# A change to a kernel

A Trainium2 kernel in Tile for eight cores. Each change is traced through the code before it is run; then its result is given, and at the end why.

## The inputs

From the reference program:

~~~python
D_MODEL = 2048
BATCH = 1
SEQ = 256
DEPTH = 2
CHUNK = 64
N_EVEN = (DEPTH + 1) // 2
N_ODD = DEPTH // 2
POOL_WIDTH = D_MODEL // 2
POOL_WINDOWS = (2, 4, 8, 16)
POOL_GROUP = POOL_WIDTH // len(POOL_WINDOWS)
GLA_HEADS = 4
GLA_DV = (D_MODEL // 2) // GLA_HEADS
GLA_DK = GLA_DV // 2
GLA_GATE_RANK = 16
GLA_TAU = 16.0
OFF_Q = POOL_WIDTH
OFF_K = OFF_Q + GLA_HEADS * GLA_DK
OFF_V = OFF_K + GLA_HEADS * GLA_DK
OFF_R = OFF_V + GLA_HEADS * GLA_DV
OFF_LR = OFF_R + GLA_HEADS * GLA_DV
P_AB = OFF_LR + GLA_GATE_RANK
MIX_AB = POOL_WIDTH + GLA_HEADS * GLA_DV
ATT_HEADS = 16
ATT_HEAD_DIM = D_MODEL // ATT_HEADS
ATT_PAST_CHUNKS = 8
REL_CLIP = 256
FFN_DIM = 5504
CONV_WIDTH = 3
ALPHA = (2.0 * DEPTH) ** 0.25
BETA = (8.0 * DEPTH) ** -0.25
LN_EPS = 1e-5
kernel_name = "hybrid_pool_gla_chunkattn_deepnorm_adaln"
_drawn_inputs = setup_float32
def setup_float32(seed: int = 0) -> dict:
    key = jax.random.key(0)
    ks = jax.random.split(key, 20)
    D = D_MODEL
    def nrm(k, shape, scale):
        return jax.random.normal(k, shape, jnp.float32) * scale
    return {
        "x": nrm(ks[0], (BATCH, SEQ, D), 1.0),
        "c": nrm(ks[1], (BATCH, D), 1.0),
        "w_ada": nrm(ks[2], (DEPTH, D, 6 * D), 0.2 * D ** -0.5),
        "b_ada": nrm(ks[3], (DEPTH, 6 * D), 0.01),
        "ln_g": 1.0 + nrm(ks[4], (DEPTH, 2, D), 0.02),
        "ln_b": nrm(ks[5], (DEPTH, 2, D), 0.02),
        "w_in_ab": nrm(ks[6], (N_EVEN, D, P_AB), D ** -0.5),
        "w_gate_lr": nrm(ks[7], (N_EVEN, GLA_GATE_RANK, GLA_HEADS * GLA_DK), GLA_GATE_RANK ** -0.5),
        "b_gate": nrm(ks[8], (N_EVEN, GLA_HEADS * GLA_DK), 0.1),
        "gla_norm_g": 1.0 + nrm(ks[9], (N_EVEN, GLA_HEADS * GLA_DV), 0.02),
        "w_pool": nrm(ks[10], (N_EVEN, len(POOL_WINDOWS), POOL_GROUP, POOL_GROUP), POOL_GROUP ** -0.5),
        "pool_scale": 1.0 + nrm(ks[11], (N_EVEN, POOL_WIDTH), 0.02),
        "w_out_ab": nrm(ks[12], (N_EVEN, MIX_AB, D), BETA * MIX_AB ** -0.5),
        "w_qkv": nrm(ks[13], (N_ODD, D, 3 * D), D ** -0.5),
        "rel_bias": nrm(ks[14], (N_ODD, ATT_HEADS, 2 * REL_CLIP + 1), 0.5),
        "w_o": nrm(ks[15], (N_ODD, D, D), BETA * D ** -0.5),
        "w_up": nrm(ks[16], (DEPTH, D, 2 * FFN_DIM), D ** -0.5),
        "conv_w": nrm(ks[17], (DEPTH, CONV_WIDTH, FFN_DIM), CONV_WIDTH ** -0.5),
        "conv_b": nrm(ks[18], (DEPTH, FFN_DIM), 0.02),
        "w_down": nrm(ks[19], (DEPTH, FFN_DIM, D), BETA * FFN_DIM ** -0.5),
    }
def setup_float32(seed=0):
    import zlib
    import numpy as np
    out = dict(_drawn_inputs(seed))
    spreads = {}
    factors = {'b_ada': 5.477,
     'w_gate_lr': 3.425,
     'b_gate': 8.0,
     'gla_norm_g': 8.0,
     'pool_scale': 8.0,
     'conv_b': 8.0}
    for name, (base, spread) in spreads.items():
        noise = np.random.default_rng([zlib.crc32(name.encode()), seed]).standard_normal(out[name].shape)
        drawn = base * np.exp(spread * noise) if base else spread * noise
        out[name] = __import__('jax').numpy.asarray(drawn.astype(out[name].dtype))
    for name, factor in factors.items():
        out[name] = (out[name] * factor).astype(out[name].dtype)
    return out
def setup_inputs():
    return {k: jnp.asarray(v).astype(jnp.bfloat16) for k, v in setup_float32(0).items()}
~~~

## The kernel

This version passes the check below.

~~~python
import numpy as np
import ml_dtypes
from concourse import mybir
import concourse.bass as bass
F32 = mybir.dt.float32
BF = mybir.dt.bfloat16
I32 = mybir.dt.int32
AF = mybir.ActivationFunctionType
OP = mybir.AluOpType
AX = mybir.AxisListType
ET = mybir.EngineType
CORES = ("core_a", "core_b", "hbm")
GROUPS = [list(range(8))]
ALPHA = 4.0 ** 0.25
EPS = 1e-5
NT = 16
T = 128
OWN = 16
WINDOWS = (2, 4, 8, 16)
def input_shard_spec():
    return {
        "c": (None, CORES),
        "w_ada": (None, CORES, None),
        "w_down": (None, CORES, None),
        "conv_w": (None, None, CORES),
        "conv_b": (None, CORES),
        "w_o": (None, CORES, None),
        "rel_bias": (None, CORES, None),
    }
def _tables():
    ident = np.eye(128, dtype=np.float32)
    anti = ident[::-1].copy()
    j = np.arange(128)[:, None]
    i = np.arange(128)[None, :]
    gmask = ((j // 64 == i // 64) & (j <= i)).astype(np.float32)
    base = np.concatenate([ident, anti, gmask], axis=1)
    pools = []
    cnts = []
    for w in WINDOWS:
        s_src = np.arange(256)[:, None]
        s_dst = np.arange(256)[None, :]
        cnt = np.minimum(np.arange(1, 257), w).astype(np.float32)
        m = ((s_src <= s_dst) & (s_src > s_dst - w)).astype(np.float32)
        m = m - (s_src == s_dst) * cnt[None, :]
        pools.append(np.concatenate([m[:128, :128], m[:128, 128:], m[128:, 128:]], axis=1))
        cnts.append((1.0 / cnt)[None, :])
    return base.astype(ml_dtypes.bfloat16), np.stack(pools).astype(ml_dtypes.bfloat16), np.stack(cnts).astype(np.float32)
def kernel(tc, ins, outs):
    nc = tc.nc
    base_np, pool_np, cnt_np = _tables()
    base_d = nc.inline_tensor(base_np, name="tbl_base")
    pool_d = nc.inline_tensor(pool_np, name="tbl_pool")
    cnt_d = nc.inline_tensor(cnt_np, name="tbl_cnt")
    pid = nc.partition_id()
    out = outs[0]
    from contextlib import ExitStack
    with ExitStack() as es:
        W = es.enter_context(tc.sbuf_pool(name="wts", bufs=1))
        WA = es.enter_context(tc.sbuf_pool(name="wada", bufs=12))
        C = es.enter_context(tc.sbuf_pool(name="consts", bufs=1))
        A = es.enter_context(tc.sbuf_pool(name="acts", bufs=2))
        PM = es.enter_context(tc.psum_pool(name="pmm", bufs=3))
        PA = es.enter_context(tc.psum_pool(name="paux", bufs=2))
        PL = es.enter_context(tc.psum_pool(name="pln", bufs=2))
        PD = es.enter_context(tc.psum_pool(name="pada", bufs=1))
        base = C.tile([128, 384], BF, name="base")
        pmat = C.tile([128, 384], BF, name="pmat")
        icnt = C.tile([128, 256], F32, name="icnt")
        ccol = C.tile([128, 2], BF, name="ccol")
        early = W.tile([128, 3, 4096], BF, name="early", tag="wd")
        xnat = early[:, 0, :].rearrange("p (g d) -> p g d", g=2)
        xT = early[:, 1, :].rearrange("p (t k) -> p t k", t=16)
        u0 = early[:, 2, :].rearrange("p (t k) -> p t k", t=16)
        vst = [C.tile([128, 128], BF, name="vst%d" % i) for i in range(5)]
        wg = C.tile([16, 128], BF, name="wg")
        wpool = C.tile([128, 2, 128], BF, name="wpool")
        bT = C.tile([128, 2, 2, 128], BF, name="bT")
        ident = base[:, 0:128]
        anti = base[:, 128:256]
        gmask = base[:, 256:384]
        yr_ = [C.tile([128, 8, 256], BF, name="yr%d" % g) for g in range(2)]
        ug_ = [C.tile([128, 8, 256], BF, name="ug%d" % g) for g in range(2)]
        ae_ = [C.tile([128, 8, n], F32, name="ae%d" % i) for i, n in enumerate((48, 48, 32))]
        cc = es.enter_context(tc.collective(replica_groups=GROUPS, shared_outs=[x_[:] for x_ in yr_ + ug_ + ae_], sems=23))
        es.enter_context(tc.manual_schedule(engines={ET.PE, ET.DVE, ET.Activation, ET.Pool, ET.SP}))
        nsem = [0]
        def xchg(dst, src, **kw):
            sem = cc.sems[nsem[0]]
            nsem[0] += 1
            inc = cc.remote_dma_broadcast_einops(dst, src, remote_sem=sem, **kw)
            cc.wait_inc(sem, inc, acquire=[dst])
        q2 = nc.scalar
        q2.dma_start(out=ccol[:], in_=ins["c"].rearrange("o (p k) -> p (o k)", k=2))
        q2.dma_start(out=base[:], in_=base_d[:, :])
        q2.dma_start(out=vst[1][0:96, :], in_=ins["b_ada"][0].rearrange("(r f) -> r f", f=128))
        q2.dma_start(out=vst[4][0:1, :], in_=ins["gla_norm_g"][0:1, bass.ds(pid * 128, 128)])
        q2.dma_start(out=vst[4][1:2, :], in_=ins["pool_scale"][0:1, bass.ds(pid * 128, 128)])
        q2.dma_start(out=vst[4][2:3, :], in_=ins["b_gate"][0:1, bass.ds((pid // 2) * 128, 128)])
        q1 = nc.sync
        small = [
            lambda: q1.dma_start(out=wg[:], in_=ins["w_gate_lr"][0][:, bass.ds((pid // 2) * 128, 128)]),
            lambda: q1.dma_start(out=pmat[:], in_=pool_d[:, :, :].rearrange("w a b -> (w a) b")[bass.ds((pid // 2) * 128, 128), :]),
            lambda: q1.dma_start(out=icnt[:], in_=cnt_d[:, :, :].rearrange("w o s -> (w o) s")[bass.ds(pid // 2, 1), :].broadcast_to([128, 256])),
            lambda: q1.dma_start(out=wpool[:], in_=ins["w_pool"][0].rearrange("g (k c) d -> c (g k) d", c=128)[:, bass.ds((pid // 2) * 2, 2), bass.ds((pid % 2) * 128, 128)]),
        ]
        def late_loads():
            q = nc.gpsimd
            q.dma_start(out=vst[0][0:64, :], in_=ins["ln_g"].rearrange("l i (t f) -> (l i t) f", f=128))
            q.dma_start(out=vst[0][64:128, :], in_=ins["ln_b"].rearrange("l i (t f) -> (l i t) f", f=128))
            q.dma_start(out=vst[2][0:96, :], in_=ins["b_ada"][1].rearrange("(r f) -> r f", f=128))
            q.dma_start(out=vst[3][0:24, 0:112], in_=ins["conv_w"][:, :, 0:448].rearrange("l i (r f) -> (l i) r f", f=112))
            q.dma_start(out=vst[3][24:36, 0:120], in_=ins["conv_w"][:, :, 448:688].rearrange("l i (r f) -> (l i) r f", f=120))
            q.dma_start(out=vst[3][36:44, 0:112], in_=ins["conv_b"][:, 0:448].rearrange("l (r f) -> l r f", f=112))
            q.dma_start(out=vst[3][44:48, 0:120], in_=ins["conv_b"][:, 448:688].rearrange("l (r f) -> l r f", f=120))
            for h in range(2):
                for k in range(2):
                    a = ins["rel_bias"][0, h, 129 + 128 * k:129 + 128 * k + 128]
                    ap = bass.AP(tensor=a.tensor, offset=a.offset, ap=[[1, 128], [1, 128]])
                    q.dma_start(out=bT[:, h, k, :], in_=ap)
        hist = []
        def wload(out_, in_, us, lim=3.3):
            i = nc.sync.dma_start(out=out_, in_=in_)
            tot = us
            for j in range(len(hist) - 1, -1, -1):
                tot += hist[j][1]
                if tot > lim:
                    tc.add_manual_dep(i.ins, hist[j][0].ins.name, mybir.DependencyInfo(mybir.DependencyClass.Sync, mybir.DependencyReason.DATA), reason="pace")
                    break
            hist.append((i, us))
        wq = nc.sync
        wada = ins["w_ada"]
        w_in = ins["w_in_ab"][0].rearrange("(k p) n -> p k n", p=128)
        wi = W.tile([128, 16, 912], BF, name="wi", tag="mixa")
        wo_ = W.tile([128, 2, 2048], BF, name="wo_", tag="mixb")
        def load_win():
            p2 = pid // 2
            cols = [
                (896, None, 16),
                (768, p2 * 128 + 1536, 128),
                (640, p2 * 128 + 1024, 128),
                (512, pid * 128 + 3072, 128),
                (0, p2 * 256 + 2048, 256),
                (256, p2 * 256, 256),
            ]
            for dst, off, n in cols:
                for k0 in ((0, 8) if n > 16 else (0,)):
                    kn = 8 if n > 16 else 16
                    s = w_in[:, k0:k0 + kn, bass.ds(off, n)] if off is not None else w_in[:, k0:k0 + kn, 4096:4112]
                    wload(wi[:, k0:k0 + kn, dst:dst + n], s, 1.5 if n > 16 else 0.9, 4.6)
                    if small:
                        small.pop(0)()
        def load_wout():
            w = ins["w_out_ab"][0]
            for k in range(2):
                for h in range(2):
                    wload(wo_[:, k, h * 1024:(h + 1) * 1024], w[bass.ds(pid * 128 + k * 1024, 128), h * 1024:(h + 1) * 1024], 0.8)
        JC = ((0, 336), (336, 352))
        JT = ((0, 112), (112, 112), (224, 112), (336, 112), (448, 120), (568, 120))
        def load_up(l):
            wu = ins["w_up"][l].rearrange("(k p) n -> p k n", p=128)
            ts = []
            for ci, (c0, cn) in enumerate(JC):
                g_ = W.tile([128, 16, cn], BF, name="wug%d%d" % (l, ci), tag="wug%d" % ci)
                a_ = W.tile([128, 16, cn], BF, name="wua%d%d" % (l, ci), tag="wua%d" % ci)
                for t_, off in ((g_, 5504 + c0), (a_, c0)):
                    for k0 in (0, 4, 8, 12):
                        wload(t_[:, k0:k0 + 4, :], wu[:, k0:k0 + 4, bass.ds(pid * 688 + off, cn)], 1.05)
                ts.append((g_, a_))
            return ts
        def load_down(l):
            wd = W.tile([128, 6, 2048], BF, name="wd%d" % l, tag="wd")
            w = ins["w_down"][l]
            for q in range(4):
                cs = slice(q * 512, (q + 1) * 512)
                for j in (0, 2):
                    wload(wd[0:112, j:j + 2, cs], w[j * 112:(j + 2) * 112, cs].rearrange("(j p) f -> p j f", p=112), 0.73)
                wload(wd[0:120, 4:6, cs], w[448:688, cs].rearrange("(j p) f -> p j f", p=120), 0.78)
            return wd
        wqk = W.tile([128, 16, 768], BF, name="wqk", tag="mixa")
        wo2 = W.tile([128, 2, 2048], BF, name="wo2", tag="mixb")
        def load_qkv():
            w = ins["w_qkv"][0].rearrange("(k p) n -> p k n", p=128)
            for i in (1, 0, 2):
                for k0 in (0, 4, 8, 12):
                    wload(wqk[:, k0:k0 + 4, i * 256:(i + 1) * 256], w[:, k0:k0 + 4, bass.ds(pid * 256 + i * 2048, 256)], 0.8)
            for k in range(2):
                for h in range(2):
                    wload(wo2[:, k, h * 1024:(h + 1) * 1024], ins["w_o"][0][k * 128:(k + 1) * 128, h * 1024:(h + 1) * 1024], 0.8)
        ones = C.tile([128, 128], F32, name="ones")
        nc.vector.memset(ones[:], 1.0 / 2048.0)
        one1 = C.tile([128, 1], F32, name="one1")
        nc.vector.memset(one1[:], 1.0)
        epst = C.tile([128, 1], F32, name="epst")
        nc.vector.memset(epst[:], EPS)
        cmask = C.tile([128, 256], F32, name="cmask")
        nc.vector.memset(cmask[:], 1.0)
        for i in range(4):
            nc.vector.memset(cmask[:, 64 * i:64 * i + 1], 0.0)
        ce = C.tile([128, 2], F32, name="ce")
        nc.scalar.activation(ce[:], ccol[:], AF.Tanh, scale=0.5)
        nc.vector.tensor_scalar(ce[:], ce[:], 0.5, 0.5, op0=OP.mult, op1=OP.add)
        cond = C.tile([128, 2], BF, name="cond")
        nc.vector.tensor_tensor(cond[:], ccol[:], ce[:], OP.mult)
        modT = [C.tile([128, 96], F32, name="mod%d" % l) for l in range(2)]
        vT = [C.tile([128, 128], F32, name="vT%d" % i) for i in range(5)]
        vA_ = C.tile([128, 128], F32, name="vTalpha")
        pd_all = PD.tile([128, 448], F32, name="adaps", tag="ada")
        ada_ps = pd_all[:, 0:192].rearrange("p (l c) -> p l c", l=2)
        ada_w = {}
        def warm(n):
            for _ in range(n):
                nc.tensor.matmul(pd_all[:, 192:448], ident, base[:, 0:256], start=True, stop=True)
        def vec_t(i, rows, cols=128):
            ps = PA.tile([128, 128], BF, name="vtp", tag="aux")
            nc.tensor.transpose(ps[0:cols, 0:rows], vst[i][0:rows, 0:cols], ident[0:rows, 0:rows])
            if i in (1, 4):
                nc.vector.tensor_copy(vT[i][0:cols, 0:rows], ps[0:cols, 0:rows])
            else:
                nc.scalar.copy(vT[i][0:cols, 0:rows], ps[0:cols, 0:rows])
        def ada_load(l, v):
            for h in range(4):
                t = WA.tile([128, 2, 512], BF, name="wa")
                c0 = v * 2048 + h * 512
                wload(t[:], wada[l].rearrange("(p k) f -> p k f", k=2)[:, :, c0:c0 + 512], 0.8)
                ada_w[(l, v, h)] = t
        def ada_mm(l, v):
            for h in range(4):
                wt = ada_w.pop((l, v, h))
                for t in range(4):
                    c = v * 16 + h * 4 + t
                    for k in range(2):
                        nc.tensor.matmul(ada_ps[:, l, c:c + 1], wt[:, k, t * 128:(t + 1) * 128], cond[:, k:k + 1], start=(k == 0), stop=(k == 1))
        ngath = [0]
        def ada_gather(*parts):
            i = ngath[0]
            ngath[0] += 1
            every = ae_[i % 3]
            n = sum(v1 - v0 for _, v0, v1 in parts) * 16
            mine = A.tile([128, n], F32, name="am%d" % i, tag="am", bufs=1)
            o = 0
            for l, v0, v1 in parts:
                w = (v1 - v0) * 16
                nc.scalar.copy(mine[:, o:o + w], ada_ps[:, l, v0 * 16:v1 * 16])
                o += w
            xchg(every[:, :, 0:n], mine[:], repeat="R p f -> S p R f")
            def finish():
                o = 0
                for l, v0, v1 in parts:
                    w = (v1 - v0) * 16
                    m = modT[l][:, v0 * 16:v1 * 16]
                    nc.vector.tensor_reduce(m, every[:, :, o:o + w].rearrange("p r c -> p c r"), axis=AX.X, op=OP.add)
                    nc.vector.tensor_tensor(m, m, vT[1 + l][:, v0 * 16:v1 * 16], OP.add)
                    o += w
            return finish
        def mod(l, v):
            return modT[l][:, v * 16:(v + 1) * 16]
        def lng(l, i, tab=None):
            tab = vT[0] if tab is None else tab
            return tab[:, (l * 2 + i) * 16:(l * 2 + i + 1) * 16]
        def lnb(l, i, tab=None):
            tab = vT[0] if tab is None else tab
            return tab[:, 64 + (l * 2 + i) * 16:64 + (l * 2 + i + 1) * 16]
        def cvw(l, i, j, m):
            if i < 3:
                r = (l * 3 + i) * 4 + j if j < 4 else 24 + (l * 3 + i) * 2 + j - 4
            else:
                r = 36 + l * 4 + j if j < 4 else 44 + l * 2 + j - 4
            return vT[3][0:m, r:r + 1]
        gng = C.tile([128, 1], F32, name="gng")[:]
        psc = vT[4][:, 1:2]
        bgt = vT[4][:, 2:3]
        coef = {}
        def make_coef(l, i):
            if (l, i) == (1, 1):
                return
            ml, s_, c_ = (l, 3, 4) if i == 0 else (l + 1, 0, 1)
            sp = C.tile([128, 16], F32, name="sp%d%d" % (l, i))
            nc.vector.tensor_scalar(sp[:], mod(ml, c_), 1.0, None, op0=OP.add)
            ca = C.tile([128, 16], F32, name="ca%d%d" % (l, i))
            cb = C.tile([128, 16], F32, name="cb%d%d" % (l, i))
            nc.vector.tensor_tensor(ca[:], lng(l, i), sp[:], OP.mult)
            nc.vector.tensor_tensor(cb[:], lnb(l, i), sp[:], OP.mult)
            nc.vector.tensor_tensor(cb[:], cb[:], mod(ml, s_), OP.add)
            coef[(l, i)] = (ca, cb)
        gates = {}
        def make_gate(l, i):
            gp = C.tile([128, 16], F32, name="gp%d%d" % (l, i))
            nc.vector.tensor_scalar(gp[:], mod(l, 2 if i == 0 else 5), 1.0, None, op0=OP.add)
            gates[(l, i)] = gp
        def bc(ap):
            return ap.unsqueeze(2).broadcast_to([128, 16, OWN])
        def bck(ap):
            return ap.unsqueeze(1).broadcast_to([128, 16, OWN])
        def quad(lhs, rhs_list, yp, tq, on_act=False):
            ps = PM.tile([128, 4, 128], F32, name="pj", tag="mm")
            for i in range(4):
                t = tq * 4 + i
                for k, r in enumerate(rhs_list):
                    nc.tensor.matmul(ps[:, i, :], lhs(k, t), r, start=(k == 0), stop=(k == len(rhs_list) - 1))
            o = yp[:, :, tq * 4:tq * 4 + 4, :].rearrange("p s t k -> p t s k")
            i_ = ps[:].rearrange("p t (s k) -> p t s k", s=8)
            if tq % 2 == 0 and not on_act:
                nc.vector.tensor_copy(o, i_)
            else:
                nc.scalar.copy(o, i_)
        def new_yp():
            return A.tile([128, 8, 16, OWN], BF, name="yp", tag="yp")
        def send(g, yp, t0=0, t1=16):
            xchg(yr_[g][:, :, t0 * OWN:t1 * OWN], yp[:, :, t0:t1, :].rearrange("p s t k -> p s (t k)"), rearrange="R p S f -> S p R f")
        def project(lhs, rhs_list, g, hook=None):
            yp = new_yp()
            for tq in range(4):
                quad(lhs, rhs_list, yp, tq, hook is not None)
                if hook is not None:
                    hook(tq)
            send(g, yp)
        xres = [None, None]
        u_of = [None, None]
        FINE = "fine"
        def rsqrt_steps(y, rs, tn, between=None):
            nc.vector.tensor_scalar(y.bitcast(I32), rs.bitcast(I32), -0.5, 1597466888.0, op0=OP.mult, op1=OP.add)
            yield
            for it, c in enumerate((1.5008789, 1.5000006)):
                nc.vector.tensor_tensor(tn, y, y, OP.mult)
                if it == 0 and between is not None:
                    between()
                yield
                nc.vector.scalar_tensor_tensor(tn, tn, -0.5, rs, op0=OP.mult, op1=OP.mult)
                yield
                nc.vector.scalar_tensor_tensor(y, tn, c, y, op0=OP.add, op1=OP.mult)
                yield
        def rsqrt(*a):
            for _ in rsqrt_steps(*a):
                pass
        def ln(l, i, g, nh=1):
            yr = yr_[g]
            ys = PL.tile([128, 16, OWN], F32, name="ys", tag="ln")
            gp = gates[(l, i)]
            v = A.tile([128, 16, OWN], F32, name="v", tag="v", bufs=2)
            sq = A.tile([128, 16, OWN], F32, name="sq", tag="sq", bufs=1)
            st = A.tile([128, nh, 2, OWN], F32, name="st", tag="st%d" % nh, bufs=2)
            w = 16 // nh
            for h in range(nh):
                ts = slice(h * w, (h + 1) * w)
                for r in range(8):
                    nc.tensor.matmul(ys[:, ts, :].rearrange("p t k -> p (t k)"), ident, yr[:, r, h * w * OWN:(h + 1) * w * OWN], start=(r == 0), stop=(r == 7))
                nc.vector.tensor_tensor(v[:, ts, :], ys[:, ts, :], gp[:, ts].unsqueeze(2).broadcast_to([128, w, OWN]), OP.mult)
                nc.vector.tensor_tensor(v[:, ts, :], v[:, ts, :], xres[g][:, ts, :], OP.add)
                nc.scalar.activation(sq[:, ts, :], v[:, ts, :], AF.Square)
                nc.vector.tensor_reduce(st[:, h, 0, :], v[:, ts, :].rearrange("p t k -> p k t"), axis=AX.X, op=OP.add)
                nc.vector.tensor_reduce(st[:, h, 1, :], sq[:, ts, :].rearrange("p t k -> p k t"), axis=AX.X, op=OP.add)
                yield
            mp = PL.tile([128, 2, OWN], F32, name="mp", tag="ln")
            for h in range(nh):
                nc.tensor.matmul(mp[:].rearrange("p a k -> p (a k)"), ones[:], st[:, h, :, :].rearrange("p a k -> p (a k)"), start=(h == 0), stop=(h == nh - 1))
            mm = A.tile([128, 2, OWN], F32, name="mm", tag="mmv")
            nc.vector.tensor_copy(mm[:], mp[:])
            rs = A.tile([128, OWN], F32, name="rs", tag="rs")
            nc.vector.scalar_tensor_tensor(rs[:], mm[:, 0, :], -1.0, mm[:, 0, :], op0=OP.mult, op1=OP.mult)
            yield FINE
            xm = A.tile([128, 16, OWN], F32, name="xm", tag="xm", bufs=2)
            nc.vector.tensor_tensor(xm[:], v[:], bck(mm[:, 0, :]), OP.subtract)
            nc.vector.tensor_tensor(rs[:], mm[:, 1, :], rs[:], OP.add)
            yield FINE
            nc.vector.tensor_scalar(rs[:], rs[:], 0.0, EPS, op0=OP.max, op1=OP.add)
            yield FINE
            y = A.tile([128, OWN], F32, name="y", tag="y")
            tn = A.tile([128, OWN], F32, name="tn", tag="tn")
            last = (l, i) == (1, 1)
            ca, cb = (lng(l, i), lnb(l, i)) if last else (coef[(l, i)][0][:], coef[(l, i)][1][:])
            tmp = A.tile([128, 16, OWN], F32, name="tmpu", tag="tmpu", bufs=1)
            for _ in rsqrt_steps(y[:], rs[:], tn[:], lambda: nc.vector.tensor_tensor(tmp[:], xm[:], bc(ca), OP.mult)):
                yield FINE
            nc.vector.tensor_tensor(tmp[:], tmp[:], bck(y[:]), OP.mult)
            if not last:
                us = A.tile([128, 16, OWN], BF, name="us", tag="us", bufs=2)
                nc.vector.tensor_tensor(us[:], tmp[:], bc(cb), OP.add)
                ug = ug_[g]
                xchg(ug[:], us[:].rearrange("p t k -> p (t k)"), repeat="R p f -> S p R f")
                u_of[g] = lambda t: ug[:, :, t * OWN:(t + 1) * OWN]
                yield
                xr = A.tile([128, 16, OWN], F32, name="xr%d" % g, tag="xr%d" % g, bufs=1)
                nc.vector.tensor_tensor(xm[:], xm[:], bck(y[:]), OP.mult)
                nc.vector.tensor_tensor(xr[:], xm[:], bc(lng(l, i, vA_)), OP.mult)
                nc.vector.tensor_tensor(xr[:], xr[:], bc(lnb(l, i, vA_)), OP.add)
                xres[g] = xr
                return
            xf = A.tile([128, 2, OWN, 8], BF, name="xf", tag="us", bufs=2)
            for h in range(2):
                nc.vector.tensor_tensor(xf[:, h, :, :].rearrange("p k q -> p q k"), tmp[:].rearrange("p (q h) k -> p h q k", h=2)[:, h], cb.rearrange("p (q h) -> p h q", h=2)[:, h].unsqueeze(2).broadcast_to([128, 8, OWN]), OP.add)
            yield
            fo = PA.tile([128, 2, 128], BF, name="fo", tag="aux")
            for h in range(2):
                nc.tensor.transpose(fo[:, h, :], xf[:, h, :, :].rearrange("p k q -> p (k q)"), ident)
            xo = A.tile([128, 2, 128], BF, name="xo", tag="vn")
            nc.vector.tensor_copy(xo[:], fo[:])
            xe = ug_[g]
            xchg(xe[:], xo[:].rearrange("p h f -> p (h f)"), repeat="R p f -> S p R f")
            oa = out[0, g * 128:g * 128 + 128, :]
            o_ap = bass.AP(tensor=oa.tensor, offset=oa.offset, ap=[[256, 128], [16 * 2048, 8], [1, 256]])
            nc.sync.dma_start(out=o_ap, in_=xe[:])
        def go(gen, n=1):
            for _ in range(n):
                while next(gen, None) is FINE:
                    pass
        def weave(*gens):
            live = list(gens)
            while live:
                for g_ in list(live):
                    if next(g_, None) is not FINE:
                        live.remove(g_)
        DK = 128 ** -0.5
        def mixer0(u0, hookB):
            def u(k, g=None):
                return u0[:, k, :] if g is None else u0[:, k, g * 128:(g + 1) * 128]
            lp = PA.tile([16, 256], F32, name="lp", tag="aux")
            for k in range(16):
                nc.tensor.matmul(lp[:], wi[:, k, 896:912], u(k), start=(k == 0), stop=(k == 15))
            lrT = A.tile([16, 256], BF, name="lrT", tag="lrT", bufs=1)
            nc.vector.tensor_copy(lrT[:], lp[:])
            kq = PM.tile([128, 2, 256], F32, name="kq", tag="mm")
            gps = PA.tile([128, 256], F32, name="gps", tag="aux")
            for i, c0 in ((0, 768), (1, 640)):
                for k in range(16):
                    nc.tensor.matmul(kq[:, i, :], wi[:, k, c0:c0 + 128], u(k), start=(k == 0), stop=(k == 15))
                if i == 0:
                    nc.tensor.matmul(gps[:], wg[:], lrT[:], start=True, stop=True)
            vec_t(4, 3)
            nc.vector.tensor_scalar(gng, vT[4][:, 0:1], 0.5, None, op0=OP.mult)
            ab = A.tile([128, 256], F32, name="ab", tag="sq", bufs=1)
            nc.scalar.activation(ab[:], gps[:], AF.Abs, bias=bgt)
            nc.scalar.activation(ab[:], ab[:], AF.Exp, scale=-1.0)
            nc.scalar.activation(ab[:], ab[:], AF.Ln, bias=one1[:])
            la = A.tile([128, 256], F32, name="la", tag="tmpu", bufs=1)
            nc.vector.tensor_scalar(la[:], gps[:], bgt, 0.0, op0=OP.add, op1=OP.min)
            nc.vector.tensor_tensor(la[:], la[:], ab[:], OP.subtract)
            bcum = A.tile([128, 256], F32, name="bcum", tag="v", bufs=2)
            nc.vector.tensor_tensor_scan(bcum[:], cmask[:], la[:], 0.0, op0=OP.mult, op1=OP.add)
            eb = A.tile([128, 256], F32, name="eb", tag="eb", bufs=1)
            enb = A.tile([128, 256], F32, name="enb", tag="xm", bufs=2)
            nc.scalar.activation(eb[:], bcum[:], AF.Exp, scale=1.0 / 16.0)
            nc.scalar.activation(enb[:], bcum[:], AF.Exp, scale=-1.0 / 16.0)
            pr = PM.tile([128, 256], F32, name="pr", tag="mm")
            for k in range(16):
                nc.tensor.matmul(pr[:], wi[:, k, 512:640], u(k), start=(k == 0), stop=(k == 15))
            qd = A.tile([128, 256], BF, name="qd", tag="qd", bufs=1)
            nc.vector.scalar_tensor_tensor(qd[:], kq[:, 1, :], DK, eb[:], op0=OP.mult, op1=OP.mult)
            kf = A.tile([128, 256], F32, name="kf", tag="xm", bufs=2)
            nc.vector.tensor_tensor(kf[:], kq[:, 0, :], enb[:], OP.mult)
            kb = A.tile([128, 256], BF, name="kb", tag="kb", bufs=1)
            nc.scalar.copy(kb[:], kf[:])
            kd = A.tile([128, 256], BF, name="kd", tag="kd", bufs=1)
            nc.vector.tensor_tensor(kd[:].rearrange("p (c t) -> p c t", t=64), kf[:].rearrange("p (c t) -> p c t", t=64), eb[:].rearrange("p (c t) -> p c t", t=64)[:, :, 63:64].broadcast_to([128, 4, 64]), OP.mult)
            th = A.tile([128, 256], F32, name="th", tag="sq", bufs=1)
            nc.scalar.activation(th[:], pr[:], AF.Tanh, scale=0.5)
            vn = []
            for g in range(2):
                pv = PM.tile([128, 256], F32, name="pv%d" % g, tag="mm")
                for k in range(16):
                    nc.tensor.matmul(pv[:], u(k, g), wi[:, k, 0:256], start=(k == 0), stop=(k == 15))
                t_ = A.tile([128, 256], BF, name="vn%d" % g, tag="vn")
                if g == 0:
                    nc.vector.tensor_copy(t_[:], pv[:])
                else:
                    nc.scalar.copy(t_[:], pv[:])
                vn.append(t_)
            ktp = PA.tile([128, 2, 128], BF, name="ktp", tag="aux")
            sp = PA.tile([128, 2, 128], F32, name="sp", tag="aux")
            for g in range(2):
                nc.tensor.transpose(ktp[:, g, :], kd[:, g * 128:(g + 1) * 128], ident)
            for g in range(2):
                nc.tensor.matmul(sp[:, g, :], kb[:, g * 128:(g + 1) * 128], qd[:, g * 128:(g + 1) * 128], start=True, stop=True)
            kdn = A.tile([128, 2, 128], BF, name="kdn", tag="kdn", bufs=1)
            nc.scalar.copy(kdn[:], ktp[:])
            sm = A.tile([128, 2, 128], BF, name="sm", tag="sm", bufs=1)
            nc.vector.tensor_tensor(sm[:], sp[:], gmask.unsqueeze(1).broadcast_to([128, 2, 128]), OP.mult)
            rc = A.tile([128, 256], F32, name="rc", tag="tmpu", bufs=1)
            nc.vector.scalar_tensor_tensor(rc[:], th[:], 1.0, pr[:], op0=OP.add, op1=OP.mult)
            pn = []
            nbs = [None]
            nfs = []
            pps = [PM.tile([128, 256], F32, name="pp%d" % g, tag="mm") for g in range(2)]
            def pool_mm(g, k0, k1):
                for k in range(k0, k1):
                    nc.tensor.matmul(pps[g][:], u(k, g), wi[:, k, 256:512], start=(k == 0), stop=(k == 15))
                if k1 == 16:
                    t_ = A.tile([128, 256], BF, name="pn%d" % g, tag="pn")
                    nc.scalar.copy(t_[:], pps[g][:])
                    pn.append(t_)
            def chunk_state(c):
                up = PA.tile([128, 256], F32, name="up", tag="aux")
                r0 = (c % 2) * 64
                nc.tensor.matmul(up[:], kdn[r0:r0 + 64, c // 2, :], vn[c // 2][r0:r0 + 64, :], start=True, stop=True)
                nf = A.tile([128, 256], F32, name="nf", tag="nf")
                if c == 0:
                    nc.vector.tensor_copy(nf[:], up[:])
                else:
                    nc.vector.scalar_tensor_tensor(nf[:], nfs[-1][:], eb[:, c * 64 + 63:c * 64 + 64], up[:], op0=OP.mult, op1=OP.add)
                nb = A.tile([128, 256], BF, name="nb", tag="nb", bufs=3)
                nc.scalar.copy(nb[:], nf[:])
                nbs.append(nb)
                nfs.append(nf)
            pool_mm(0, 0, 4)
            chunk_state(0)
            chunk_state(1)
            pool_mm(0, 4, 16)
            chunk_state(2)
            pool_mm(1, 0, 10)
            op_ = PL.tile([128, 2, 256], F32, name="op_", tag="ln")
            for ci in range(4):
                g, c = ci // 2, ci % 2
                oc = op_[c * 64:(c + 1) * 64, g, :]
                nc.tensor.matmul(oc, sm[:, g, c * 64:(c + 1) * 64], vn[g][:], start=True, stop=(ci == 0))
                if ci > 0:
                    nc.tensor.matmul(oc, qd[:, ci * 64:(ci + 1) * 64], nbs[ci][:], start=False, stop=True)
            pool_mm(1, 10, 16)
            vec_t(0, 128)
            vec_t(2, 96)
            vec_t(3, 48, 120)
            dp = PA.tile([128, 2, 256], F32, name="dp", tag="aux")
            for f in range(2):
                fs = slice(f * 128, (f + 1) * 128)
                nc.tensor.matmul(dp[:, f, 0:128], pn[0][:, fs], pmat[:, 0:128], start=True, stop=True)
                nc.tensor.matmul(dp[:, f, 128:256], pn[0][:, fs], pmat[:, 128:256], start=True, stop=False)
                nc.tensor.matmul(dp[:, f, 128:256], pn[1][:, fs], pmat[:, 256:384], start=False, stop=True)
            ada_mm(0, 2)
            fin02 = ada_gather((0, 2, 3))
            warm(14)
            ba = A.tile([128, 2, 2], F32, name="ba", tag="ba", bufs=1)
            for g in range(2):
                bs = A.tile([128, 6], F32, name="bs", tag="bs")
                nc.vector.bn_stats(bs[:], op_[:, g, :])
                nc.vector.bn_aggr(ba[:, g, :], bs[:])
            dd = A.tile([128, 2, 256], BF, name="dd", tag="dd", bufs=1)
            rs = A.tile([128, 3, 2], F32, name="rs0", tag="rs0", bufs=1)
            nc.vector.tensor_scalar(rs[:, 0, :], ba[:, :, 1], EPS, None, op0=OP.add)
            rsqrt(rs[:, 1, :], rs[:, 0, :], rs[:, 2, :], lambda: nc.vector.tensor_tensor(dd[:], dp[:], icnt[:].unsqueeze(1).broadcast_to([128, 2, 256]), OP.mult))
            yap = PA.tile([128, 256], F32, name="yap", tag="aux")
            for f in range(2):
                nc.tensor.matmul(yap[:], wpool[:, f, :], dd[:, f, :], start=(f == 0), stop=(f == 1))
            warm(5)
            ya = A.tile([128, 256], BF, name="ya", tag="ya", bufs=1)
            nc.scalar.activation(ya[:], yap[:], AF.Copy, scale=psc)
            on = A.tile([128, 2, 128], BF, name="on", tag="on", bufs=1)
            otp = PA.tile([128, 2, 128], BF, name="otp", tag="aux")
            yb = A.tile([128, 256], BF, name="yb", tag="yb", bufs=1)
            for g in range(2):
                nc.vector.tensor_scalar(on[:, g, :], op_[:, g, bass.ds((pid % 2) * 128, 128)], ba[:, g, 0:1], rs[:, 1, g:g + 1], op0=OP.subtract, op1=OP.mult)
            for g in range(2):
                gs = slice(g * 128, (g + 1) * 128)
                nc.tensor.transpose(otp[:, g, :], on[:, g, :], ident)
            for g in range(2):
                gs = slice(g * 128, (g + 1) * 128)
                nc.vector.scalar_tensor_tensor(yb[:, gs], otp[:, g, :], gng, rc[:, gs], op0=OP.mult, op1=OP.mult)
            warm(2)
            for g in range(2):
                gs = slice(g * 128, (g + 1) * 128)
                project(lambda k, t: wo_[:, k, t * 128:(t + 1) * 128], [ya[:, gs], yb[:, gs]], g, hookB if g == 1 else None)
                if g == 0:
                    fin02()
                    make_gate(0, 0)
        kT = [C.tile([128, 256], BF, name="kT%d" % h) for h in range(2)]
        vA = C.tile([128, 2, 256], BF, name="vA")
        def mixer1(g, fill=lambda: None):
            u = u_of[g]
            pq = PM.tile([128, 4, 128], F32, name="pq", tag="mm")
            for i, c0 in enumerate((256, 384, 0, 128)):
                for k in range(16):
                    nc.tensor.matmul(pq[:, i, :], wqk[:, k, c0:c0 + 128], u(k), start=(k == 0), stop=(k == 15))
                if i == 1:
                    yield
            for h in range(2):
                nc.vector.tensor_copy(kT[h][:, g * 128:(g + 1) * 128], pq[:, h, :])
            qT = A.tile([128, 2, 128], BF, name="qT", tag="qT")
            nc.scalar.activation(qT[:], pq[:, 2:4, :], AF.Copy, scale=DK)
            yield
            pv = PM.tile([128, 2, 128], F32, name="pv", tag="mm")
            for i in range(2):
                for k in range(16):
                    nc.tensor.matmul(pv[:, i, :], wqk[:, k, 512 + i * 128:640 + i * 128], u(k), start=(k == 0), stop=(k == 15))
            vt = A.tile([128, 2, 128], BF, name="vt", tag="vt")
            nc.vector.tensor_copy(vt[:], pv[:])
            yield
            nk = (g + 1) * 128
            oT = A.tile([128, 2, 128], BF, name="oT", tag="oT")
            ss = []
            for h in range(2):
                s_ = PA.tile([128, 256], F32, name="s_", tag="aux")
                for b in range(g + 1):
                    nc.tensor.matmul(s_[:, b * 128:(b + 1) * 128], qT[:, h, :], kT[h][:, b * 128:(b + 1) * 128], start=True, stop=False)
                    nc.tensor.matmul(s_[:, b * 128:(b + 1) * 128], bT[:, h, g - b, :], anti, start=False, stop=True)
                ss.append(s_)
            pvt = PL.tile([128, 2, 128], BF, name="pvt", tag="ln")
            for i in range(2):
                nc.tensor.transpose(pvt[:, i, :], vt[:, i, :], ident)
            fill()
            yield FINE
            pbs = []
            for h in range(2):
                s_ = ss[h]
                mx = A.tile([128, 1], F32, name="mx", tag="mx")
                nc.vector.tensor_reduce(mx[:], s_[:, 0:nk], axis=AX.X, op=OP.max, negate=True)
                p_ = A.tile([128, 256], F32, name="p_", tag="nf")
                sm_ = A.tile([128, 1], F32, name="sm_", tag="sm_")
                nc.scalar.activation(p_[:, 0:nk], s_[:, 0:nk], AF.Exp, bias=mx[:], accum_out=sm_[:])
                pbs.append((p_, sm_))
                yield FINE
            nc.scalar.copy(vA[:, g, :], pvt[:].rearrange("p a b -> p (a b)"))
            pTs = []
            for h in range(2):
                p_, sm_ = pbs[h]
                nc.vector.reciprocal(sm_[:], sm_[:])
                yield FINE
                pb = A.tile([128, 256], BF, name="pb", tag="pb")
                nc.vector.tensor_scalar(pb[:, 0:nk], p_[:, 0:nk], sm_[:], None, op0=OP.mult)
                pTs.append(pb)
                yield FINE
            for h in range(2):
                pt = PA.tile([128, 2, 128], BF, name="pt", tag="aux")
                for b in range(g + 1):
                    nc.tensor.transpose(pt[:, b, :], pTs[h][:, b * 128:(b + 1) * 128], ident)
                pT = A.tile([128, 2, 128], BF, name="pT", tag="pT")
                nc.vector.tensor_copy(pT[:, 0:g + 1, :], pt[:, 0:g + 1, :])
                yield FINE
                pTs[h] = pT
            yield
            for h in range(2):
                po = PA.tile([128, 128], F32, name="po", tag="aux")
                for b in range(g + 1):
                    nc.tensor.matmul(po[:], vA[:, b, h * 128:(h + 1) * 128], pTs[h][:, b, :], start=(b == 0), stop=(b == g))
                nc.scalar.copy(oT[:, h, :], po[:])
            yield
            project(lambda k, t: wo2[:, k, t * 128:(t + 1) * 128], [oT[:, 0, :], oT[:, 1, :]], g)
        hist_ = C.tile([128, 2, 6, 2], F32, name="hist_")
        nc.vector.memset(hist_[:], 0.0)
        class Ffn:
            def __init__(self, l, g, wts):
                self.l, self.g, self.wts, self.u = l, g, wts, u_of[g]
                self.hT = A.tile([128, 6, 128], BF, name="hT", tag="hT")
            def up(self, j, mid=lambda: None):
                l, g, u, hT = self.l, self.g, self.u, self.hT
                jo, m = JT[j]
                gt, at = self.wts[j // 3]
                c0 = jo - JC[j // 3][0]
                pf = PM.tile([128, 2, 128], F32, name="pf", tag="mm")
                for w, t_ in ((0, gt), (1, at)):
                    for k in range(16):
                        nc.tensor.matmul(pf[0:m, w, :], t_[:, k, c0:c0 + m], u(k), start=(k == 0), stop=(k == 15))
                mid()
                gt_ = A.tile([128, 130], F32, name="gb", tag="gb")
                gb = gt_[0:m, :]
                o = 0
                nc.scalar.copy(gb[:, 2:130], pf[0:m, 0, :])
                if g == 0:
                    nc.vector.memset(gb[:, 0:2], 0.0)
                    nc.gpsimd.tensor_copy(hist_[0:m, l, j, :], gb[:, 128:130])
                else:
                    nc.vector.tensor_copy(gb[:, 0:2], hist_[0:m, l, j, :])
                t1 = A.tile([128, 128], F32, name="t1", tag="s0")
                nc.scalar.activation(t1[0:m, :], pf[0:m, 0, :], AF.Identity, bias=cvw(l, 3, j, m), scale=cvw(l, 2, j, m))
                nc.vector.scalar_tensor_tensor(t1[0:m, :], gb[:, o + 1:o + 129], cvw(l, 1, j, m), t1[0:m, :], op0=OP.mult, op1=OP.add)
                nc.vector.scalar_tensor_tensor(t1[0:m, :], gb[:, o:o + 128], cvw(l, 0, j, m), t1[0:m, :], op0=OP.mult, op1=OP.add)
                ge = A.tile([128, 128], F32, name="ge", tag="s1")
                nc.scalar.activation(ge[0:m, :], t1[0:m, :], AF.Gelu_apprx_tanh)
                nc.vector.tensor_tensor(hT[0:m, j, :], pf[0:m, 1, :], ge[0:m, :], OP.mult)
            def down(self, wd, q0=0, q1=4, halves=False):
                if q0 == 0:
                    self.yp = new_yp()
                for q in range(q0, q1):
                    quad(lambda k, t: wd[0:JT[k][1], k, t * 128:(t + 1) * 128], [self.hT[0:JT[j][1], j, :] for j in range(6)], self.yp, q)
                if halves:
                    send(self.g, self.yp, q0 * 4, q1 * 4)
                elif q1 == 4:
                    send(self.g, self.yp)
        nc.vector.memset(vst[3][:], 0.0)
        ada_load(0, 0)
        ada_load(0, 1)
        for g in range(2):
            wload(xnat[:, g, :], ins["x"][0][128 * g:128 * (g + 1), :], 1.6)
        load_win()
        load_wout()
        warm(8)
        ada_mm(0, 0)
        warm(5)
        ada_mm(0, 1)
        vec_t(1, 96)
        warm(4)
        fin = ada_gather((0, 0, 2))
        late_loads()
        for g in range(2):
            for tq in range(4):
                ps = PM.tile([128, 4, 128], BF, name="xtp", tag="mm")
                for i in range(4):
                    t = tq * 4 + i
                    nc.tensor.transpose(ps[:, i, :], xnat[:, g, t * 128:(t + 1) * 128], ident)
                o = xT[:, tq * 4:tq * 4 + 4, g * 128:(g + 1) * 128]
                if g == 0 and tq % 2 == 0:
                    nc.vector.tensor_copy(o, ps[:])
                else:
                    nc.scalar.copy(o, ps[:])
        fin()
        sc1p = C.tile([128, 16], F32, name="sc1p")
        nc.vector.tensor_scalar(sc1p[:], mod(0, 1), 1.0, None, op0=OP.add)
        for t in range(16):
            for g in range(2):
                gs = slice(g * 128, (g + 1) * 128)
                if g == 0 or t % 4 == 0:
                    nc.vector.tensor_scalar(u0[:, t, gs], xT[:, t, gs], sc1p[:, t:t + 1], modT[0][:, t:t + 1], op0=OP.mult, op1=OP.add)
                else:
                    nc.scalar.activation(u0[:, t, gs], xT[:, t, gs], AF.Identity, scale=sc1p[:, t:t + 1], bias=modT[0][:, t:t + 1])
        warm(12)
        for g in range(2):
            xres[g] = A.tile([128, 16, OWN], F32, name="xr%d" % g, tag="xr%d" % g, bufs=1)
            nc.vector.tensor_scalar(xres[g][:], xT[:, :, bass.ds(pid * 16 + g * 128, 16)], ALPHA, None, op0=OP.mult)
        for v in (2, 3, 4):
            ada_load(0, v)
        lA, lB = ln(0, 0, 0), ln(0, 0, 1)
        fins = []
        def hookB(tq):
            if tq == 1:
                ada_mm(0, 3)
                ada_mm(0, 4)
                fins.append(ada_gather((0, 3, 5)))
                go(lA)
        mixer0(u0, hookB)
        fin = fins[0]
        for h in range(2):
            nc.vector.memset(bT[0:64, h, 0, 0:64], -1e30)
        nc.vector.tensor_scalar(vA_[:], vT[0][:], ALPHA, None, op0=OP.mult)
        up0 = load_up(0)
        ada_load(0, 5)
        ada_load(1, 0)
        ada_load(1, 1)
        dn0 = load_down(0)
        fin()
        make_coef(0, 0)
        warm(4)
        go(lA)
        warm(10)
        go(lB)
        warm(6)
        fA, fB = Ffn(0, 0, up0), Ffn(0, 1, up0)
        fA.up(0, lambda: go(lB))
        fB.u = u_of[1]
        go(lA)
        fA.up(1)
        go(lB)
        for j in range(2, 6):
            fA.up(j)
        fB.up(0)
        ada_mm(0, 5)
        ada_mm(1, 0)
        ada_mm(1, 1)
        load_qkv()
        for v in (2, 3, 4):
            ada_load(1, v)
        fin = ada_gather((0, 5, 6), (1, 0, 2))
        fA.down(dn0)
        lA, lB = ln(0, 1, 0), ln(0, 1, 1)
        fB.up(1)
        def first():
            fin()
            make_gate(0, 1)
            make_coef(0, 1)
            go(lA)
        fB.up(2, first)
        fB.up(3, lambda: go(lA))
        fB.up(4)
        go(lA)
        fB.up(5)
        mA = mixer1(0, lambda: [ada_mm(1, v) for v in (2, 3, 4)])
        go(mA)
        fB.down(dn0)
        up1 = load_up(1)
        dn1 = load_down(1)
        go(mA, 2)
        go(lB)
        weave(mA, lB)
        fin = ada_gather((1, 2, 5))
        ada_load(1, 5)
        go(mA, 2)
        go(lB)
        mB = mixer1(1, lambda: warm(10))
        go(mB)
        fin()
        make_gate(1, 0)
        make_coef(1, 0)
        lA, lB = ln(1, 0, 0), ln(1, 0, 1)
        go(mB)
        go(lA)
        go(mB)
        weave(lA, mB)
        go(mB, 2)
        go(lA)
        fA = Ffn(1, 0, up1)
        fA.up(0)
        fA.up(1, lambda: go(lB))
        fA.up(2, lambda: go(lB))
        fB = Ffn(1, 1, up1)
        fA.up(3)
        go(lB)
        fA.up(4)
        fA.up(5)
        fB.up(0)
        fB.up(1)
        ada_mm(1, 5)
        fin = ada_gather((1, 5, 6))
        fB.up(2)
        fA.down(dn1)
        lA, lB = ln(1, 1, 0), ln(1, 1, 1, 2)
        fB.up(3)
        fin()
        make_gate(1, 1)
        fB.up(4, lambda: go(lA))
        fB.up(5)
        warm(8)
        go(lA)
        fB.down(dn1, 0, 2, True)
        go(lA)
        fB.down(dn1, 2, 4, True)
        warm(8)
        go(lB)
        warm(8)
        go(lB)
        warm(8)
        go(lB)
        warm(16)
        go(lB)
~~~

## The check

Each version is built for the chip and then run in the instruction-level simulator with its race detector on. The run must end, and the outputs must be finite and agree with the reference within bounds. A version can fail by a data race, a semaphore race, a deadlock, NaN or inf, wrong values, a read of memory that it has not written, or a refusal by the build. The simulator fills memory that was never written with NaN and refuses most reads of bytes that still belong to an earlier tile. Tile gives a tile its slot at its first write; tiles of one tag take their slots in the order in which the code first writes them, while other ready work may be reordered; a deadlock over slots is found when the kernel is built.

## Change 1, to the kernel above

~~~diff
--- before.py
+++ after.py
@@ -525,7 +525,7 @@
                 nc.tensor.matmul(dp[:, f, 128:256], pn[1][:, fs], pmat[:, 256:384], start=False, stop=True)
             ada_mm(0, 2)
             fin02 = ada_gather((0, 2, 3))
-            warm(14)
+            warm(3)
             ba = A.tile([128, 2, 2], F32, name="ba", tag="ba", bufs=1)
             for g in range(2):
                 bs = A.tile([128, 6], F32, name="bs", tag="bs")
@@ -538,7 +538,7 @@
             yap = PA.tile([128, 256], F32, name="yap", tag="aux")
             for f in range(2):
                 nc.tensor.matmul(yap[:], wpool[:, f, :], dd[:, f, :], start=(f == 0), stop=(f == 1))
-            warm(5)
+            warm(4)
             ya = A.tile([128, 256], BF, name="ya", tag="ya", bufs=1)
             nc.scalar.activation(ya[:], yap[:], AF.Copy, scale=psc)
             on = A.tile([128, 2, 128], BF, name="on", tag="on", bufs=1)
@@ -724,18 +724,18 @@
                 go(lA)
         mixer0(u0, hookB)
         fin = fins[0]
-        for h in range(2):
-            nc.vector.memset(bT[0:64, h, 0, 0:64], -1e30)
-        nc.vector.tensor_scalar(vA_[:], vT[0][:], ALPHA, None, op0=OP.mult)
         up0 = load_up(0)
         ada_load(0, 5)
         ada_load(1, 0)
         ada_load(1, 1)
         dn0 = load_down(0)
-        fin()
-        make_coef(0, 0)
+        def fin_steps(f, l, i):
+            f()
+            yield FINE
+            make_coef(l, i)
+            yield FINE
         warm(4)
-        go(lA)
+        weave(lA, fin_steps(fin, 0, 0))
         warm(10)
         go(lB)
         warm(6)
@@ -743,13 +743,18 @@
         fA.up(0, lambda: go(lB))
         fB.u = u_of[1]
         go(lA)
+        for h in range(2):
+            nc.vector.memset(bT[0:64, h, 0, 0:64], -1e30)
+        nc.vector.tensor_scalar(vA_[:], vT[0][:], ALPHA, None, op0=OP.mult)
         fA.up(1)
         go(lB)
         for j in range(2, 6):
             fA.up(j)
+            if j == 4:
+                ada_mm(0, 5)
+            if j == 5:
+                ada_mm(1, 0)
         fB.up(0)
-        ada_mm(0, 5)
-        ada_mm(1, 0)
         ada_mm(1, 1)
         load_qkv()
         for v in (2, 3, 4):
@@ -768,13 +773,17 @@
         fB.up(4)
         go(lA)
         fB.up(5)
-        mA = mixer1(0, lambda: [ada_mm(1, v) for v in (2, 3, 4)])
+        ada_mm(1, 2)
+        warm(6)
+        fB.down(dn0)
+        mA = mixer1(0, lambda: ada_mm(1, 4))
         go(mA)
-        fB.down(dn0)
         up1 = load_up(1)
         dn1 = load_down(1)
-        go(mA, 2)
+        go(mA)
         go(lB)
+        go(mA)
+        ada_mm(1, 3)
         weave(mA, lB)
         fin = ada_gather((1, 2, 5))
         ada_load(1, 5)
~~~

### Trace

1. The hunks in order.
 - `warm(14)` becomes `warm(3)` and `warm(5)` becomes `warm(4)`: fewer filler matmuls into `pd_all[:, 192:448]`.
 - After `mixer0`, the `bT` memsets (corner `[0:64, h, 0, 0:64]`) and the `vA_` write are removed from before `load_up(0)`. `fin()` and `make_coef(0, 0)` become a generator `fin_steps`, woven with `lA`.
 - The `bT` memsets and the `vA_` write reappear after `go(lA)` and before `fA.up(1)`.
 - `ada_mm(0, 5)` and `ada_mm(1, 0)` move into the `fA.up(j)` loop at j = 4 and j = 5. They touch PSUM columns of `ada_ps` and slots of tag `wa`.
 - `fB.down(dn0)` moves ahead of `mixer1(0, ...)`. `ada_mm(1, 2)`, `(1, 4)` and `(1, 3)` are split up around it, and `go(mA, 2)` is split around `go(lB)`.

2. Fewer warm matmuls: does anything read columns 192:448 of `pd_all`? No printed line does; `ada_ps = pd_all[:, 0:192]` is the only other view. A `start=True` in that bank clears its has_written bits, but each `ada_mm` column's pair k = 0, 1 is issued back to back, so no warm falls between the two. Removing fillers disturbs no pair.

3. The weave of `lA` with `fin_steps(fin, 0, 0)`: is `coef[(0, 0)]` set before it is read? `lA` was advanced once in `hookB`, to the bare `yield` in the `h` loop (nh = 1).
 - Round 1: `lA` does `mp`, `mm`, `rs` and yields FINE; `fin_steps` runs `f()`.
 - Round 2: `lA` does `xm` and the `rs` add; `fin_steps` runs `make_coef(0, 0)`, which fills `coef`.
 - Round 3: `lA` does the max/add on `rs` and yields FINE; `fin_steps` ends and is removed.
 - Round 4: `lA` reads `coef[(l, i)]`, which round 2 has set.
 
 `make_coef(0, 0)` takes `mod(0, 3)` and `mod(0, 4)`, which `f()` wrote in round 1, since its gather was `(0, 3, 5)`.

4. Where does the weave leave `lA`? The rsqrt steps each yield FINE. Then come `tmp`, `us` and `xchg(ug[:], ...)`, then a bare `yield`. `next` returns None there, `live.remove(g_)` drops it, and the loop ends. `lA` is therefore parked just before `xr = A.tile(...)`, the same place a plain `go(lA)` would have left it.

5. The moved `vA_` write: who writes `vA_` before its first read? The only writer printed is `nc.vector.tensor_scalar(vA_[:], vT[0][:], ALPHA, None, op0=OP.mult)`. The readers are in `ln`: `nc.vector.tensor_tensor(xr[:], xm[:], bc(lng(l, i, vA_)), OP.mult)` and the following `lnb(l, i, vA_)` add. Calls in trace order:
 - `hookB`: `go(lA)`, first segment.
 - `weave(lA, ...)`: second segment, up to the bare yield.
 - `go(lB)`: its first segment.
 - `fA.up(0, lambda: go(lB))`: its second segment, up to its bare yield.
 - `fB.u = u_of[1]`.
 - `go(lA)`: third segment. It resumes after the yield, allocates `xr0`, multiplies `xm` by `y`, then reads `vA_[:, 0:16]` and `vA_[:, 64:80]`.
 - Only then do the `bT` memsets and the `vA_` write come.

 The read thus precedes the sole write. Could a scheduler swap them? The code enters `tc.manual_schedule` with DVE among its engines, and both are `nc.vector` instructions. Tracing also sees the read first, so any dependency derived is write-after-read, never the order that the values need. In the old order the write stood before `load_up(0)`, ahead of every third segment.

6. Does any earlier line fill `vA_` under another name? It is its own tile, `C.tile([128, 128], F32, name="vTalpha")`, in pool `consts`; `vec_t` writes `vT[i]`, not `vA_`. No memset covers it. A tile gets its slot at its first write, so at this read it has no written bytes at all. The suspicion becomes a finding: `xr0` of layer 0 is built from memory that was never written, in every schedule.

7. The `bT` memsets in the new place: the first reader is `mixer1`'s `bT[:, h, g - b, :]` matmul, far later than `fA.up(1)`. The loads of `bT` are in `late_loads()`, earlier in the trace. That part of the move keeps its order.

8. `ada_mm(0, 5)` and `(1, 0)` inside the `fA` loop: are their weights queued? `ada_load(0, 5)`, `(1, 0)` and `(1, 1)` are traced before `dn0`, 12 tiles in the 12 `wa` slots, after sets 2, 3 and 4 of layer 0 were consumed in `mixer0`. `ada_load(1, 2..4)` still follows `ada_mm(1, 1)`, so all 12 old tiles have been read by then. The gather `(0, 5, 6), (1, 0, 2)` still follows all three.

9. `fB.down(dn0)` before `mixer1(0)`: `load_down(1)` reuses tag `wd` and remains after `fB.down`. `send` writes `yr_[1]`, which the `lB` pass of `(0, 1)` reads at a later `go(lB)`. Segments of `mA` come out equal: one, one, then one more after `go(lB)`, three in all before `weave(mA, lB)`, as before. The fill is `ada_mm(1, 4)`, inside the weave; 2 and 3 precede it, and `ada_gather((1, 2, 5))` follows the weave. All three sets are computed before they are gathered.

10. Weighing. Steps 2, 3, 4, 7, 8 and 9 give no failure. Step 5 gives one that is certain: the third segment of `lA` for layer 0 reads `vA_` before its only write, on the same engine. The uninitialised bytes are NaN in the simulator, so an output NaN would be the later symptom, but the read of unwritten memory is met first. The forecast is that the version fails on that read.

Verdict before the run: it reads memory that it has not written, or goes out of bounds (chance of passing: 3 in 100).

### Result

The version read memory that it had not written, or went out of bounds.

~~~text
concourse.bass_interp.WorkerFailure: Worker process crashed during simulation: 1 (exit code 1), 2 (exit code 1), 3 (exit code 1), 4 (exit code 1), 5 (exit code 1), 6 (exit code 1), 7 (exit code 1), 8 (exit code 1)
Worker 1 raised RuntimeError: Attempt to read data for sbuf tensor vTalpha_184 (id: 43) accessed memory that's uninitialized
(The other workers' errors are in this exception's `raised`, and on stderr.)
~~~

## Trying a fix

Steps 5 and 6 found this fault: `vTalpha_184` in worker 1's message is the tile `vA_`, the unwritten scale of `xr0`. The repair must put its sole write ahead of the first third segment; directly before that `go(lA)` keeps it late, as the change intends.

~~~diff
--- before.py
+++ after.py
@@ -743,8 +743,8 @@
         fA.up(0, lambda: go(lB))
         fB.u = u_of[1]
+        nc.vector.tensor_scalar(vA_[:], vT[0][:], ALPHA, None, op0=OP.mult)
         go(lA)
         for h in range(2):
             nc.vector.memset(bT[0:64, h, 0, 0:64], -1e30)
-        nc.vector.tensor_scalar(vA_[:], vT[0][:], ALPHA, None, op0=OP.mult)
         fA.up(1)
         go(lB)
~~~

The write of all 128 columns of `vA_` now precedes every third segment of layer 0, and `vec_t(0, 128)` filled `vT[0]` in `mixer0`. No tile, slot or semaphore is added. The `bT` memsets still precede `mixer1`. The remaining risk is a second fault in the woven `fin_steps` or the moved `fB.down(dn0)`, hidden because the run stopped early; segment counts and the 12 `wa` slots give none. Chance of passing: 93 in 100.

The patched version passed the check.

The run confirms that one write of `vA_` ahead of the third segment of `lA` cures the fault in the simulator; the patched version was not run on a chip. It adds no wait beyond the order that the values need. It gives up only the place of that one line behind `go(lA)`. The other hunks passed together with it, so none is proven alone. The later `go(lB)` read already stood behind the write and needs no mending.

## Why change 1 failed

The rule that decides is from the code and the check: a generator's later segment is traced where it is resumed, and a read traced ahead of a tile's sole write gets no order behind that write. Before the change, the write stood ahead of every third segment.

A chip would be harmed too (not run): the code would build the layer 0 residual of group 0 from whatever bytes lay in that tile.

The trace in hindsight. The forecast was right. Step 5 decided it, by listing each resumption of `lA` and placing the third before the sole write. Step 6 closed the chance of another writer. Both hold.

Recounted: in step 3 `coef[(0, 0)]` is set in round 2 and read in round 4. In step 8, three sets of four loads fill the 12 `wa` slots. In step 9, three segments of `mA` precede the weave, and the fill falls inside it. `lB` reaches its `vA_` read only at the `go(lB)` after `fA.up(1)`, behind the write, so only the pass of group 0 read the tile unwritten.

The patched version keeps the edits of steps 2, 3, 7, 8 and 9, and the check found no fault in them taken together.

To carry over. When a tile's only write is moved among calls that resume generators, list which segment each earlier call executes and check that none of them reads the tile.
